# A change to a kernel

A Trainium2 kernel in Tile for eight cores. Each change is traced through the code before it is run; then its result is given, and at the end why.

## The inputs

From the reference program:

~~~python
D_MODEL = 1024
BATCH = 1
SEQ = 256
DEPTH = 1
HG_HEADS = 4
HG_DK = 128
HG_DV = 128
HG_W = HG_HEADS * HG_DV
HG_CHUNK = 64
HG_F_MIN = 1e-6
DA_HEADS = 4
DA_DQK = 64
DA_DV = 2 * DA_DQK
DA_W = DA_HEADS * DA_DV
DA_QBLOCK = 128
MASK_VALUE = -1e30
RW_HEADS = 8
RW_DH = 64
RW_W = RW_HEADS * RW_DH
RW_LORA_W = 64
RW_LORA_A = 64
RW_LORA_G = 128
RW_IN_SIZES = (RW_W, RW_W, RW_W, RW_LORA_W, RW_LORA_A, RW_LORA_G)
RW_IN_W = 1792
RW_GN_EPS = 64e-5
IN_SIZES = (HG_HEADS * HG_DK, HG_HEADS * HG_DK, HG_W, HG_W,
            DA_HEADS * 2 * DA_DQK, DA_HEADS * 2 * DA_DQK, DA_W, RW_IN_W)
IN_W = 5376
N_BRANCH = 3
MIX_W = HG_W + DA_W + RW_W
N_EXPERTS = 16
N_GROUPS = 4
EXPERTS_PER_GROUP = 4
TOP_K = 2
D_EXPERT = 512
ALPHA = (2.0 * DEPTH) ** 0.25
BETA = (8.0 * DEPTH) ** -0.25
LN_EPS = 1e-5
RMS_EPS = 1e-6
kernel_name = "hybrid_hgrn2_diffattn_rwkv7_groupmoe_deepnorm"
_drawn_inputs = setup_float32
def setup_float32(seed: int = 0) -> dict:
    key = jax.random.key(0)
    ks = iter(jax.random.split(key, 40))
    L, D = DEPTH, D_MODEL
    def nrm(shape, std):
        return std * jax.random.normal(next(ks), shape, jnp.float32)
    return {
        "x": nrm((BATCH, SEQ, D), 1.0),
        "c": nrm((BATCH, D), 1.0),
        "w_ada": nrm((L, D, 6 * D), 0.5 * D ** -0.5),
        "b_ada": nrm((L, 6 * D), 0.02),
        "w_in": nrm((L, D, IN_W), D ** -0.5),
        "hg_lb_logits": nrm((L, HG_HEADS * HG_DK), 1.0),
        "hg_norm_g": 1.0 + nrm((L, HG_DV), 0.02),
        "da_lambda": nrm((L, 4, DA_DQK), 0.1),
        "da_subln_g": 1.0 + nrm((L, DA_DV), 0.02),
        "rw_mu": jax.random.uniform(next(ks), (L, RW_IN_W), jnp.float32),
        "rw_w0": -1.0 + nrm((L, RW_W), 0.5),
        "rw_w_up": nrm((L, RW_LORA_W, RW_W), 0.1),
        "rw_a0": nrm((L, RW_W), 0.1),
        "rw_a_up": nrm((L, RW_LORA_A, RW_W), RW_LORA_A ** -0.5),
        "rw_g_up": nrm((L, RW_LORA_G, RW_W), RW_LORA_G ** -0.5),
        "rw_k_k": 0.85 + nrm((L, RW_W), 0.02),
        "rw_k_a": 1.0 + nrm((L, RW_W), 0.02),
        "rw_r_k": nrm((L, RW_HEADS, RW_DH), 0.1),
        "rw_gn_g": 1.0 + nrm((L, RW_W), 0.02),
        "rw_gn_b": nrm((L, RW_W), 0.02),
        "w_merge": nrm((L, N_BRANCH, D, D), D ** -0.5),
        "b_merge": nrm((L, N_BRANCH, D), 0.02),
        "w_branch": nrm((L, MIX_W, D), BETA * HG_W ** -0.5),
        "w_out": nrm((L, D, D), BETA * D ** -0.5),
        "ln_g": 1.0 + nrm((L, 2, D), 0.02),
        "ln_b": nrm((L, 2, D), 0.02),
        "w_router": nrm((D, N_EXPERTS), D ** -0.5),
        "router_bias": nrm((N_EXPERTS,), 0.01),
        "w_exp_gate": nrm((L, N_EXPERTS, D, D_EXPERT), D ** -0.5),
        "w_exp_up": nrm((L, N_EXPERTS, D, D_EXPERT), D ** -0.5),
        "w_exp_down": nrm((L, N_EXPERTS, D_EXPERT, D), BETA * D_EXPERT ** -0.5),
    }
def setup_float32(seed=0):
    import zlib
    import numpy as np
    out = dict(_drawn_inputs(seed))
    spreads = {}
    factors = {'hg_norm_g': 3.818,
     'da_lambda': 2.688,
     'da_subln_g': 3.991,
     'rw_k_k': 8.0,
     'rw_k_a': 3.735,
     'rw_gn_g': 8.0,
     'rw_gn_b': 8.0,
     'b_merge': 4.056}
    for name, (base, spread) in spreads.items():
        noise = np.random.default_rng([zlib.crc32(name.encode()), seed]).standard_normal(out[name].shape)
        drawn = base * np.exp(spread * noise) if base else spread * noise
        out[name] = __import__('jax').numpy.asarray(drawn.astype(out[name].dtype))
    for name, factor in factors.items():
        out[name] = (out[name] * factor).astype(out[name].dtype)
    return out
def setup_inputs():
    return {k: jnp.asarray(v).astype(jnp.bfloat16) for k, v in setup_float32(0).items()}
~~~

## The kernel

This version passes the check below. Parts that the changes do not touch are left out, as marked.

~~~python
import ml_dtypes
import numpy as np
import concourse.bass as bass
from concourse import mybir
BF = mybir.dt.bfloat16
F32 = mybir.dt.float32
ALU = mybir.AluOpType
ACTF = mybir.ActivationFunctionType
AX = mybir.AxisListType
GROUP = [list(range(8))]
ALPHA = 2.0 ** 0.25
KAPPA = float(np.exp(-0.5))
LEVELS = (64, 32, 16, 8, 4)
LN_EPS, RMS_EPS, GN_EPS, KK_EPS = 1e-5, 1e-6, 64e-5, 1e-12
NLF_MAX = float(-np.log(1e-6))
ECLIP = 1e15
def input_shard_spec():
    a8 = ("core_a", "core_b", "hbm")
    return {
        "w_merge": (None, None, None, a8),
        "b_merge": (None, None, a8),
        "w_branch": (None, None, a8),
# ... lines 23 to 35 left out
    }
def _common_table():
    s = np.arange(128)[:, None]
    t = np.arange(128)[None, :]
    parts = [np.eye(128)]
# ... lines 41 to 50 left out
    return np.concatenate([np.asarray(p, np.float32) for p in parts], axis=1).astype(ml_dtypes.bfloat16)
def _core_table():
    out = np.zeros((8, 128, 528), np.float32)
    i = np.arange(128)[:, None]
# ... lines 55 to 65 left out
def kernel(tc, ins, outs):
    nc = tc.nc
    V, S, G, T, SP = nc.vector, nc.scalar, nc.gpsimd, nc.tensor, nc.sync
    act = S.activation
    common = nc.inline_tensor(_common_table(), name="common_tab")
    percore = nc.inline_tensor(_core_table(), name="core_tab")
    dep = mybir.DependencyInfo(mybir.DependencyClass.Sync, mybir.DependencyReason.DATA)
    def after(i, j):
        tc.add_manual_dep(i.ins, j.ins.name, dep, reason="pace")
    with (
        tc.sbuf_pool(name="sb", bufs=1) as sb,
        tc.tile_pool(name="psum", bufs=8, space=bass.MemoryType.PSUM) as ps,
        nc.allow_low_precision("bf16 activations"),
        nc.allow_non_contiguous_dma("weight slices"),
    ):
        pools = [sb]
        phase1 = tc.sbuf_pool(name="phase1", bufs=1)
        phase2 = tc.sbuf_pool(name="phase2", bufs=1, reuse_waits="tile")
        keep = {}
        def hold(shape, dt, name):
            keep[name] = sb.tile(shape, dt, name=name)
        def st(shape, dt, name, tag=None):
            if name in keep:
                return keep[name]
            return pools[-1].tile(shape, dt, name=name, tag=tag or name)
# ... lines 91 to 93 left out
        for nm in ("pc", "npc", "omp", "mod", "modp"):
# ... lines 95 to 114 left out
        def pt(shape, dt, name):
            return ps.tile(shape, dt, name=name, tag="ps")
        S.add_instruction(mybir.InstLoadActFuncSet(act_func_set_id=6, name=nc.get_next_instruction_name(), engine=S.engine, ins=[], outs=[]))
        s1 = st([56, 128], BF, "s1")
        ctab = st([128, 1536], BF, "ctab")
        xt = st([128, 2, 1024], BF, "xt")
        wada1 = st([128, 8, 256], BF, "wada1")
        wada2 = st([128, 8, 512], BF, "wada2")
        s2 = st([48, 128], BF, "s2")
        G.memset(s2[:], 0.0)
        S.dma_start(out=s1[0:8, :], in_=ins["c"][0].rearrange("(k p) -> k p", p=128))
        S.dma_start(out=s1[8:56, :], in_=ins["b_ada"][0].rearrange("(k p) -> k p", p=128))
        S.dma_start(out=ctab[:, 0:128], in_=common[:, 0:128])
        pid = SP.partition_id()
        off256 = SP.snap(pid * 256)
        off512 = SP.snap(pid * 512)
        off128 = SP.snap((pid // 2) * 128)
        off64 = SP.snap(pid * 64)
        wav = ins["w_ada"][0].rearrange("(k p) c -> p k c", p=128)
        for q in range(2):
            SP.dma_start(out=wada1[:, 4 * q:4 * q + 4, :], in_=wav[:, 4 * q:4 * q + 4, bass.ds(off256, 256)])
        SP.dma_start(out=xt[:], in_=ins["x"][0].rearrange("(a p) d -> p a d", p=128))
        pv = V.partition_id()
        hv = V.snap((pv % 2) * 128)
        win = ins["w_in"]
        def wslice(dst, base, n, off):
            return SP.dma_start(out=dst, in_=win[0, :, bass.ds(off + base, n)].rearrange("(k p) c -> p k c", p=128))
        w_rk = st([128, 8, 128], BF, "w_rk")
        w_v = st([128, 8, 64], BF, "w_v")
        w_lo = st([128, 8, 256], BF, "w_lo")
        w_f = st([128, 8, 128], BF, "w_f")
        w_q = st([128, 8, 128], BF, "w_q")
        w_oiv = st([128, 8, 384], BF, "w_oiv")
        w_dq = st([128, 8, 128], BF, "w_dq")
        w_dk = st([128, 8, 128], BF, "w_dk")
        SP.dma_start(out=w_lo[:], in_=win[0, :, 5120:5376].rearrange("(k p) c -> p k c", p=128))
        wslice(w_rk[:, :, 0:64], 3584, 64, off64)
        wslice(w_rk[:, :, 64:128], 4096, 64, off64)
        wslice(w_v[:], 4608, 64, off64)
        S.dma_start(out=s2[0:16, :], in_=ins["ln_g"][0].rearrange("a (k p) -> (a k) p", p=128))
        S.dma_start(out=s2[16:32, :], in_=ins["ln_b"][0].rearrange("a (k p) -> (a k) p", p=128))
        S.dma_start(out=s2[32:35, :], in_=ins["b_merge"][0])
        S.dma_start(out=s2[35:37, :], in_=ins["rw_mu"][0, 1536:1792].rearrange("(a p) -> a p", p=128))
        for row, nm in ((39, "rw_w0"), (40, "rw_a0"), (41, "rw_k_k"), (42, "rw_k_a")):
            S.dma_start(out=s2[row:row + 1, 0:64], in_=ins[nm][0:1, :])
        S.dma_start(out=s2[43:44, 0:64], in_=ins["rw_r_k"][0, :, :])
        SP.dma_start(out=s2[37:38, 0:64], in_=ins["rw_mu"][0:1, bass.ds(off64, 64)])
        SP.dma_start(out=s2[37:38, 64:128], in_=ins["rw_mu"][0:1, bass.ds(off64 + 512, 64)])
        SP.dma_start(out=s2[38:39, 0:64], in_=ins["rw_mu"][0:1, bass.ds(off64 + 1024, 64)])
        wup = st([128, 2, 64], BF, "wup")
        G.memset(wup[:], 0.0)
        gup = st([128, 64], BF, "gup")
        S.dma_start(out=wup[0:64, 0, :], in_=ins["rw_w_up"][0])
        S.dma_start(out=wup[64:128, 1, :], in_=ins["rw_a_up"][0])
        S.dma_start(out=gup[:], in_=ins["rw_g_up"][0])
        SP.dma_start(out=ctab[:, 128:], in_=common[:, 128:])
        SP.dma_start(out=wada2[:], in_=wav[:, :, bass.ds(off512 + 2048, 512)])
        ktab = st([128, 528], BF, "ktab")
        SP.dma_start(out=ktab[:], in_=percore[bass.ds(pid, 1)].rearrange("o p c -> (o p) c"))
        wslice(w_f[:], 512, 128, off128)
        wslice(w_q[:], 0, 128, off128)
        wslice(w_oiv[:, :, 0:128], 1536, 128, off128)
        wslice(w_oiv[:, :, 128:256], 1024, 128, off128)
        wslice(w_dq[:], 2048, 128, off128)
        wslice(w_dk[:], 2560, 128, off128)
        wslice(w_oiv[:, :, 256:384], 3072, 128, off128)
        gng = st([128, 64], BF, "gng")
        gnb = st([128, 64], BF, "gnb")
        hng = st([128, 128], BF, "hng")
        dsg = st([128, 128], BF, "dsg")
        dlm = st([128, 256], BF, "dlm")
        SP.dma_start(out=gng[:], in_=ins["rw_gn_g"][0:1, :].to_broadcast([128, 64]))
        SP.dma_start(out=gnb[:], in_=ins["rw_gn_b"][0:1, :].to_broadcast([128, 64]))
        SP.dma_start(out=hng[:], in_=ins["hg_norm_g"][0:1, :].to_broadcast([128, 128]))
        SP.dma_start(out=dsg[:], in_=ins["da_subln_g"][0:1, :].to_broadcast([128, 128]))
        SP.dma_start(out=dlm[:], in_=ins["da_lambda"].rearrange("o a d -> o (a d)").to_broadcast([128, 256]))
        ident = ctab[:, 0:128]
        hgmask = ctab[:, 128:896].rearrange("p (l t) -> p l t", l=6)
        m2 = ctab[:, 896:1152].rearrange("p (a t) -> p a t", a=2)
        ml = ctab[:, 1152:1280]
# ... lines 195 to 197 left out
        ones_f = st([128, 128], F32, "ones_f")
# ... lines 199 to 215 left out
        def modulation(w, nj, base, name):
            m_ps = pt([128, nj, 2], F32, name + "_ps")
            for j in range(nj):
                for k in range(8):
                    T.matmul(m_ps[:, j, :], w[:, k, 128 * j:128 * j + 128], csil[:, k, :], start=k == 0, stop=k == 7)
            ml_ = st([128, nj], F32, name + "_l")
            V.tensor_reduce(ml_[:], m_ps[:], AX.X, ALU.add)
            mr_ = st([128, 8, nj], F32, name + "_r")
            with tc.collective(replica_groups=GROUP, shared_outs=[mr_[:]], sems=1) as cc:
                (rv,) = cc.sems
                inc = cc.remote_dma_broadcast_einops(mr_[:], ml_[:], remote_sem=rv, repeat="R p f -> S p R f")
                cc.wait_inc(rv, inc, acquire=[mr_[:]])
            sl = slice(base, base + 8 * nj)
            V.tensor_tensor(mod[:, sl], mr_[:].rearrange("p r j -> p (r j)"), cb[:, 8 + base:8 + base + 8 * nj], ALU.add)
            V.tensor_scalar(modp[:, sl], mod[:, sl], 1.0, None, ALU.add)
        xT = st([128, 8, 256], BF, "xT")
        for kk in range(2):
            xp = pt([128, 4, 256], BF, "xp")
            for b in range(4):
                k = 4 * kk + b
                for a in range(2):
                    T.transpose(xp[:, b, 128 * a:128 * a + 128], xt[:, a, 128 * k:128 * k + 128], ident)
            (V.tensor_copy if kk % 2 else S.copy)(xT[:, 4 * kk:4 * kk + 4, :], xp[:])
        modulation(wada1, 2, 0, "mod1")
        uf = st([128, 8, 256], F32, "uf")
        uh = st([128, 8, 384], BF, "uh")
        ul = st([128, 8, 384], BF, "ul")
        for k in range(8):
            V.tensor_scalar(uf[:, k, :], xT[:, k, :], modp[:, 8 + k:9 + k], mod[:, k:k + 1], ALU.mult, ALU.add)
            S.copy(uh[:, k, 128:384], uf[:, k, :])
            (G if k % 2 else V).tensor_tensor(ul[:, k, 128:384], uf[:, k, :], uh[:, k, 128:384], ALU.subtract)
        V.tensor_copy(uh[:, :, 0:128], uh[:, :, bass.ds(hv + 128, 128)])
        V.tensor_copy(ul[:, :, 0:128], ul[:, :, bass.ds(hv + 128, 128)])
        wm = st([128, 3, 8, 128], BF, "wm", "uf")
        SP.dma_start(out=wm[:], in_=ins["w_merge"][0].rearrange("b (k p) c -> p (b k) c", p=128))
        wb = st([128, 8, 128], BF, "wb")
        wbr = st([128, 8, 128], BF, "wbr")
        SP.dma_start(out=wb[:], in_=ins["w_branch"][0, 0:1024, :].rearrange("(k p) c -> p k c", p=128))
        rwb = ins["w_branch"][0, 1024:1536, :].rearrange("(k p) c -> p k c", p=64)
        SP.dma_start(out=wbr[0:64], in_=rwb)
        SP.dma_start(out=wbr[64:128], in_=rwb)
        wo = st([128, 8, 1024], BF, "wo")
        SP.dma_start(out=wo[:], in_=ins["w_out"][0].rearrange("(k p) c -> p k c", p=128))
        wr = st([128, 8, 16], BF, "wr")
        SP.dma_start(out=wr[:], in_=ins["w_router"].rearrange("(k p) e -> p k e", p=128))
        rbias = st([128, 16], BF, "rbias")
        SP.dma_start(out=rbias[:], in_=ins["router_bias"].rearrange("(o e) -> o e", o=1).to_broadcast([128, 16]))
        wg = [st([128, 8, 512], BF, "wg0"), None]
        wu = [st([128, 8, 512], BF, "wu0"), None]
        def load_gu(e):
            SP.dma_start(out=wg[e][:], in_=ins["w_exp_gate"][0, e].rearrange("(k p) c -> p k c", p=128))
            SP.dma_start(out=wu[e][:], in_=ins["w_exp_up"][0, e].rearrange("(k p) c -> p k c", p=128))
# ... lines 268 to 272 left out
        pc = st([128, 48], F32, "pc")
# ... lines 274 to 276 left out
        omp = st([128, 48], F32, "omp")
        V.tensor_scalar(omp[:], pc[:], -1.0, 1.0, ALU.mult, ALU.add)
        def mm8(o_, ws_, cols):
            for k in range(8):
                T.matmul(o_, ws_[k], uh[:, k, cols], start=k == 0, stop=False)
                T.matmul(o_, ws_[k], ul[:, k, cols], start=False, stop=k == 7)
        def proj(w, m, cols, name, out=None):
            p_ = pt([m, 256], F32, name) if out is None else out
            mm8(p_[:] if out is None else p_, [w[:, k, :] for k in range(8)], cols)
            return p_
        allc = slice(128, 384)
        def shift(p_, m, col, name, dst, parts=None):
            raw = st([m, 257], F32, name + "_raw")
            V.memset(raw[:, 0:1], 0.0)
            S.copy(raw[:, 1:257], p_[:])
            tmp = st([m, 256], F32, name + "_tmp")
            V.tensor_scalar(tmp[:], raw[:, 1:257], omp[0:m, col:col + 1], None, ALU.mult)
            for lo, hi, d in dst:
                V.scalar_tensor_tensor(d, raw[lo:hi, 0:256], pc[lo:hi, col:col + 1], tmp[lo:hi, :], ALU.mult, ALU.add)
        wa_ps = proj(w_lo[:, :, 0:128], 128, allc, "wa_ps")
        waT = st([128, 256], F32, "waT")
        shift(wa_ps, 128, 35, "wa", [(0, 128, waT[:])])
        gd_ps = proj(w_lo[:, :, 128:256], 128, allc, "gd_ps")
        gdT = st([128, 256], F32, "gdT")
        shift(gd_ps, 128, 36, "gd", [(0, 128, gdT[:])])
        rk_ps = proj(w_rk, 128, allc, "rk_ps")
        rT = st([64, 256], F32, "rT")
        kT = st([64, 256], F32, "kT")
        shift(rk_ps, 128, 37, "rk", [(0, 64, rT[:]), (64, 128, kT[:])])
        v_ps = proj(w_v, 64, allc, "v_ps")
        vT = st([64, 256], F32, "vT")
        shift(v_ps, 64, 38, "v", [(0, 64, vT[:])])
        modulation(wada2, 4, 16, "mod2")
        twb = st([128, 256], F32, "twb")
# ... lines 311 to 317 left out
        ya_ps = pt([64, 2, 256], F32, "ya_ps")
        wupf = st([128, 2, 64], F32, "wupf")
        G.tensor_copy(wupf[:], wup[:])
        gupf = st([128, 64], F32, "gupf")
        G.tensor_copy(gupf[:], gup[:])
        T.matmul(ya_ps[:, 0, :], wupf[:, 0, :], twb[:], start=True, stop=True)
        T.matmul(ya_ps[:, 1, :], wupf[:, 1, :], twb[:], start=True, stop=True)
        ya = st([64, 2, 256], F32, "ya")
        act(ya[:, 0, :], ya_ps[:, 0, :], ACTF.Exp, bias=npc[0:64, 39:40], scale=-1.0)
# ... lines 327 to 341 left out
        kkr = st([64, 256], F32, "kkr")
        V.tensor_scalar(kkr[:], kT[:], pc[0:64, 41:42], None, ALU.mult)
        kks = st([64, 256], F32, "kks")
        G.tensor_tensor(kks[:], kkr[:], kkr[:], ALU.mult)
        ss_ps = pt([64, 256], F32, "ss_ps")
        T.matmul(ss_ps[:], ones_f[0:64, 0:64], kks[:], start=True, stop=True)
        rn = st([64, 256], F32, "rn")
        V.tensor_scalar(rn[:], ss_ps[:], KK_EPS, None, ALU.max)
# ... lines 350 to 359 left out
        ar = st([64, 2, 2, 128], F32, "ar")
# ... lines 361 to 364 left out
        V.tensor_tensor(bk[:, 1, :], k2[:], en[:], ALU.mult)
        rkk = st([64, 256], F32, "rkk")
        V.scalar_tensor_tensor(rkk[:], rT[:], pc[0:64, 43:44], k2[:], ALU.mult, ALU.mult)
        gb_ps = pt([128, 2, 2, 128], F32, "gb_ps")
        gk_ps = pt([128, 2, 2, 128], F32, "gk_ps")
        n_ps = pt([128, 2, 128], F32, "n_ps")
        for c in range(2):
            cs = slice(128 * c, 128 * c + 128)
            rhs = ar[:, c].rearrange("p a t -> p (a t)")
            T.matmul(gb_ps[:, c].rearrange("p a t -> p (a t)"), bk[:, 0, cs], rhs, start=True, stop=True)
            T.matmul(n_ps[:, c, :], ar[:, c, 0, :], bk[:, 0, cs], start=True, stop=True)
            T.matmul(gk_ps[:, c].rearrange("p a t -> p (a t)"), bk[:, 1, cs], rhs, start=True, stop=True)
        gbm = st([128, 2, 128], BF, "gbm")
        grb = st([128, 2, 128], F32, "grb")
        gkm = st([128, 2, 2, 128], F32, "gkm")
        nm = st([128, 2, 128], BF, "nm")
# ... lines 381 to 383 left out
        for c in range(2):
            V.tensor_tensor(gkm[:, c], gk_ps[:, c], m2, ALU.mult)
            V.tensor_tensor(grb[:, c], gb_ps[:, c, 1], m2[:, 1], ALU.mult)
        tr_ps = pt([128, 4, 64], F32, "tr_ps")
        for c in range(2):
            T.transpose(tr_ps[:, c, :], vT[:, 128 * c:128 * c + 128], ident_f[0:64, 0:64])
        T.transpose(tr_ps[:, 2, :], bk[:, 0, 0:128], ident_f[0:64, 0:64])
        T.transpose(tr_ps[:, 3, :], bk[:, 1, 0:128], ident_f[0:64, 0:64])
        vtok = st([128, 4, 64], F32, "vtok")
        S.copy(vtok[:], tr_ps[:])
        mt_ps = [pt([128, 128], F32, "mt_ps%d" % c) for c in range(2)]
        mt = None
# ... lines 396 to 401 left out
        for j in range(1, 7):
            for c in range(2):
# ... lines 404 to 406 left out
                sq_ps = pt([128, 2, 128], F32, "sq_ps")
                T.matmul(sq_ps[:, 0, :], pnt[c], pn[c], start=True, stop=True)
                if j < 6:
                    T.matmul(sq_ps[:, 1, :], pn[c], pnt[c], start=True, stop=True)
# ... lines 411 to 416 left out
        for c in range(2):
            m_ = st([128, 128], F32, "mtf%d" % c)
            (V.tensor_copy if c else S.copy)(m_[:], mt_ps[c][:])
            mtf.append(m_)
        x_ps = pt([128, 2, 64], F32, "x_ps")
        w_ps = pt([128, 2, 64], F32, "w_ps")
        xs = st([128, 2, 64], F32, "xs")
        ws = st([128, 2, 64], F32, "ws")
        o_ps = pt([128, 2, 64], F32, "o_ps")
        s_ps = pt([64, 64], F32, "s_ps")
        T.matmul(x_ps[:, 0, :], gkm[:, 0, 0, :], vtok[:, 0, :], start=True, stop=True)
        S.copy(xs[:, 0, :], x_ps[:, 0, :])
        T.matmul(w_ps[:, 0, :], mtf[0][:], xs[:, 0, :], start=True, stop=True)
# ... lines 430 to 445 left out
        T.matmul(o_ps[:, 1, :], ar[:, 1, 1, :], s1s[:], start=False, stop=False)
        T.matmul(o_ps[:, 1, :], grb[:, 1, :], ws[:, 1, :], start=False, stop=True)
        eg = st([128, 256], F32, "eg")
        act(eg[:], gdT[:], ACTF.Exp, scale=-1.0)
        V.tensor_scalar(eg[:], eg[:], ECLIP, 1.0, ALU.min, ALU.add)
        act(eg[:], eg[:], ACTF.Ln)
        sgb = st([128, 256], F32, "sgb")
        act(sgb[:], eg[:], ACTF.Exp, scale=-1.0)
        g_ps = pt([128, 2, 65], F32, "g_ps")
        for c in range(2):
            T.matmul(g_ps[:, c, 0:64], sgb[:, 128 * c:128 * c + 128], gupf[:], start=True, stop=True)
            T.matmul(g_ps[:, c, 64:65], rkk[:, 128 * c:128 * c + 128], ones_f[0:64, 0:1], start=True, stop=True)
        gg = st([128, 2, 65], F32, "gg")
        S.copy(gg[:], g_ps[:])
        bst = st([128, 2, 6], F32, "bst")
        mv = st([128, 2, 2], F32, "mv")
# ... lines 462 to 464 left out
        grs = st([128, 2], F32, "grs")
# ... lines 466 to 468 left out
        on = st([128, 2, 64], F32, "on")
        orw = st([128, 2, 64], F32, "orw")
        for c in range(2):
            V.tensor_scalar(on[:, c, :], o_ps[:, c, :], mv[:, c, 0:1], grs[:, c:c + 1], ALU.subtract, ALU.mult)
        V.tensor_tensor(on[:], on[:], gng[:].unsqueeze(1).to_broadcast([128, 2, 64]), ALU.mult)
        V.tensor_tensor(on[:], on[:], gnb[:].unsqueeze(1).to_broadcast([128, 2, 64]), ALU.add)
        for c in range(2):
            V.scalar_tensor_tensor(on[:, c, :], vtok[:, c, :], gg[:, c, 64:65], on[:, c, :], ALU.mult, ALU.add)
        V.tensor_tensor(orw[:], on[:], gg[:, :, 0:64], ALU.mult)
        ownf = slice(0, 256)
        own = slice(0, 128)
        z_ps = proj(w_f, 128, ownf, "z_ps")
        ze = st([128, 256], F32, "ze")
# ... lines 482 to 508 left out
        iv2_ps = pt([128, 256], F32, "iv2_ps")
        for k in range(8):
            T.matmul(iv2_ps[:], uh[:, k, 128:256], w_oiv[:, k, 128:384], start=k == 0, stop=False)
            T.matmul(iv2_ps[:], ul[:, k, 128:256], w_oiv[:, k, 128:384], start=False, stop=k == 7)
        S.copy(ivb[:, 1, :], iv2_ps[:])
        hd = st([128, 6, 128], F32, "hd", "wada2")
        for l, hs in enumerate(LEVELS):
# ... lines 516 to 535 left out
        at = st([128, 7, 128], F32, "at", "xt")
# ... lines 537 to 572 left out
        dk_ps = proj(w_dk, 128, ownf, "dk_ps")
# ... lines 574 to 583 left out
        pe_ = st([128, 2, 256], F32, "pe_")
        sm = st([128, 2], F32, "sm")
# ... lines 586 to 588 left out
        V.tensor_tensor(sm[:, 1:2], sm[:, 1:2], lam[:], ALU.mult)
        p1 = st([128, 256], F32, "p1")
        G.tensor_scalar(p1[:], pe_[:, 1, :], sm[:, 1:2], None, ALU.mult)
        pb = st([128, 256], F32, "pb")
# ... lines 593 to 608 left out
        oda = st([128, 128], F32, "oda")
        V.scalar_tensor_tensor(oda[:], do_ps[:], dss[:], dsg[:], ALU.mult, ALU.mult)
        gt_ps = []
        gate = st([128, 3, 256], F32, "gate")
# ... lines 613 to 667 left out
        for d in range(8):
            for k in range(8):
                T.matmul(mix[:, d].rearrange("p l j -> p (l j)"), wo[:, k, 128 * d:128 * d + 128], mgR[:, k].rearrange("p l j -> p (l j)"), start=k == 0, stop=k == 7)
        def bc(col):
            return col.unsqueeze(2).to_broadcast([128, 8, 32])
        def norm(r_, name):
            act(r_[:, 1], r_[:, 0], ACTF.Square)
            rs_ = st([128, 2, 32], F32, name + "_rs")
# ... lines 676 to 709 left out
        V.tensor_scalar(x1o[:], x1o[:], ALPHA, None, ALU.mult)
        wrf = st([128, 8, 16], F32, "wrf")
        G.tensor_copy(wrf[:], wr[:])
        lg_ps = pt([32, 16], F32, "lg_ps")
# ... lines 714 to 759 left out
        for e in range(2):
            for m in range(4):
                gp = pt([128, 256], F32, "gp")
                up = pt([128, 256], F32, "up")
# ... lines 764 to 772 left out
        for d in range(8):
            yp = pt([128, 256], F32, "yp")
# ... lines 775 to 807 left out
        SP.dma_start(out=outs[0][0].rearrange("(r j) d -> j r d", j=32), in_=fR[:])
        phase2.__exit__(None, None, None)
~~~

## The check

Each version is built for the chip and then run in the instruction-level simulator with its race detector on. The run must end, and the outputs must be finite and agree with the reference within bounds. A version can fail by a data race, a semaphore race, a deadlock, NaN or inf, wrong values, a read of memory that it has not written, or a refusal by the build. The simulator fills memory that was never written with NaN and refuses most reads of bytes that still belong to an earlier tile. Tile gives a tile its slot at its first write; tiles of one tag take their slots in the order in which the code first writes them, while other ready work may be reordered; a deadlock over slots is found when the kernel is built. The race detector takes semaphore waits and drains, with what follows from them, as order. Queue order serves between TensorE's matmuls and transposes, except in the row-tile case below; on another engine it does not order a compute instruction's write after an earlier compute instruction's read, whatever the distance. It also counts as data races, when nothing orders them, two engines on one PSUM bank and 32-partition quadrant, reads included; two matmuls from different row tiles of one tiling mode into one bank and quadrant; and two Pool instructions in which different Q7 cores both read or both write the same 16 partitions, the cores being counted from each operand's start partition. A wait on an engine's compute instruction covers its earlier compute instructions. Most reads of SBUF or PSUM bytes last written under another tensor's name are refused, padding included.

## Change 1, to the kernel above

~~~diff
--- before.py
+++ after.py
@@ -74,7 +74,7 @@
         tc.add_manual_dep(i.ins, j.ins.name, dep, reason="pace")
     with (
         tc.sbuf_pool(name="sb", bufs=1) as sb,
-        tc.tile_pool(name="psum", bufs=8, space=bass.MemoryType.PSUM) as ps,
+        tc.tile_pool(name="psum", bufs=4, space=bass.MemoryType.PSUM) as ps,
         nc.allow_low_precision("bf16 activations"),
         nc.allow_non_contiguous_dma("weight slices"),
     ):
@@ -114,6 +114,8 @@
         pools.append(phase1.__enter__())
         def pt(shape, dt, name):
             return ps.tile(shape, dt, name=name, tag="ps")
+        def pw(shape, dt, name):
+            return ps.tile(shape, dt, name=name, tag="pw")
         S.add_instruction(mybir.InstLoadActFuncSet(act_func_set_id=6, name=nc.get_next_instruction_name(), engine=S.engine, ins=[], outs=[]))
         s1 = st([56, 128], BF, "s1")
         ctab = st([128, 1536], BF, "ctab")
@@ -121,25 +123,9 @@
         wada1 = st([128, 8, 256], BF, "wada1")
         wada2 = st([128, 8, 512], BF, "wada2")
         s2 = st([48, 128], BF, "s2")
-        G.memset(s2[:], 0.0)
-        S.dma_start(out=s1[0:8, :], in_=ins["c"][0].rearrange("(k p) -> k p", p=128))
-        S.dma_start(out=s1[8:56, :], in_=ins["b_ada"][0].rearrange("(k p) -> k p", p=128))
-        S.dma_start(out=ctab[:, 0:128], in_=common[:, 0:128])
-        pid = SP.partition_id()
-        off256 = SP.snap(pid * 256)
-        off512 = SP.snap(pid * 512)
-        off128 = SP.snap((pid // 2) * 128)
-        off64 = SP.snap(pid * 64)
-        wav = ins["w_ada"][0].rearrange("(k p) c -> p k c", p=128)
-        for q in range(2):
-            SP.dma_start(out=wada1[:, 4 * q:4 * q + 4, :], in_=wav[:, 4 * q:4 * q + 4, bass.ds(off256, 256)])
-        SP.dma_start(out=xt[:], in_=ins["x"][0].rearrange("(a p) d -> p a d", p=128))
-        pv = V.partition_id()
-        hv = V.snap((pv % 2) * 128)
-        win = ins["w_in"]
-        def wslice(dst, base, n, off):
-            return SP.dma_start(out=dst, in_=win[0, :, bass.ds(off + base, n)].rearrange("(k p) c -> p k c", p=128))
-        w_rk = st([128, 8, 128], BF, "w_rk")
+        wup = st([128, 2, 64], BF, "wup")
+        gup = st([128, 64], BF, "gup")
+        w_rk = st([128, 8, 2, 64], BF, "w_rk")
         w_v = st([128, 8, 64], BF, "w_v")
         w_lo = st([128, 8, 256], BF, "w_lo")
         w_f = st([128, 8, 128], BF, "w_f")
@@ -147,47 +133,41 @@
         w_oiv = st([128, 8, 384], BF, "w_oiv")
         w_dq = st([128, 8, 128], BF, "w_dq")
         w_dk = st([128, 8, 128], BF, "w_dk")
+        ktab = st([128, 528], BF, "ktab")
+        V.memset(s2[:], 0.0)
+        V.memset(wup[:], 0.0)
+        S.dma_start(out=s1[0:8, :], in_=ins["c"][0].rearrange("(k p) -> k p", p=128))
+        S.dma_start(out=ctab[:, 0:128], in_=common[:, 0:128])
+        S.dma_start(out=s1[8:56, :], in_=ins["b_ada"][0].rearrange("(k p) -> k p", p=128))
+        pid = SP.partition_id()
+        off256 = SP.snap(pid * 256)
+        off512 = SP.snap(pid * 512)
+        off128 = SP.snap((pid // 2) * 128)
+        off64 = SP.snap(pid * 64)
+        wav = ins["w_ada"][0].rearrange("(k p) c -> p k c", p=128)
+        SP.dma_start(out=wada1[:], in_=wav[:, :, bass.ds(off256, 256)])
+        SP.dma_start(out=xt[:], in_=ins["x"][0].rearrange("(a p) d -> p a d", p=128))
+        pv = V.partition_id()
+        hv = V.snap((pv % 2) * 128)
+        win = ins["w_in"]
+        def wslice(dst, base, n, off):
+            return SP.dma_start(out=dst, in_=win[0, :, bass.ds(off + base, n)].rearrange("(k p) c -> p k c", p=128))
         SP.dma_start(out=w_lo[:], in_=win[0, :, 5120:5376].rearrange("(k p) c -> p k c", p=128))
-        wslice(w_rk[:, :, 0:64], 3584, 64, off64)
-        wslice(w_rk[:, :, 64:128], 4096, 64, off64)
+        for j in range(2):
+            SP.dma_start(out=w_rk[:, :, j, :], in_=win[0, :, bass.ds(off64 + 3584 + 512 * j, 64)].rearrange("(k p) c -> p k c", p=128))
         wslice(w_v[:], 4608, 64, off64)
-        S.dma_start(out=s2[0:16, :], in_=ins["ln_g"][0].rearrange("a (k p) -> (a k) p", p=128))
-        S.dma_start(out=s2[16:32, :], in_=ins["ln_b"][0].rearrange("a (k p) -> (a k) p", p=128))
-        S.dma_start(out=s2[32:35, :], in_=ins["b_merge"][0])
-        S.dma_start(out=s2[35:37, :], in_=ins["rw_mu"][0, 1536:1792].rearrange("(a p) -> a p", p=128))
+        SP.dma_start(out=s2[35:37, :], in_=ins["rw_mu"][0, 1536:1792].rearrange("(a p) -> a p", p=128))
+        SP.dma_start(out=s2[37:38, :].rearrange("o (a q) -> o a q", a=2), in_=ins["rw_mu"][0:1, 0:1024].rearrange("o (a q) -> o a q", a=2)[:, :, bass.ds(off64, 64)])
+        SP.dma_start(out=s2[38:39, 0:64], in_=ins["rw_mu"][0:1, bass.ds(off64 + 1024, 64)])
         for row, nm in ((39, "rw_w0"), (40, "rw_a0"), (41, "rw_k_k"), (42, "rw_k_a")):
-            S.dma_start(out=s2[row:row + 1, 0:64], in_=ins[nm][0:1, :])
-        S.dma_start(out=s2[43:44, 0:64], in_=ins["rw_r_k"][0, :, :])
-        SP.dma_start(out=s2[37:38, 0:64], in_=ins["rw_mu"][0:1, bass.ds(off64, 64)])
-        SP.dma_start(out=s2[37:38, 64:128], in_=ins["rw_mu"][0:1, bass.ds(off64 + 512, 64)])
-        SP.dma_start(out=s2[38:39, 0:64], in_=ins["rw_mu"][0:1, bass.ds(off64 + 1024, 64)])
-        wup = st([128, 2, 64], BF, "wup")
-        G.memset(wup[:], 0.0)
-        gup = st([128, 64], BF, "gup")
-        S.dma_start(out=wup[0:64, 0, :], in_=ins["rw_w_up"][0])
-        S.dma_start(out=wup[64:128, 1, :], in_=ins["rw_a_up"][0])
-        S.dma_start(out=gup[:], in_=ins["rw_g_up"][0])
-        SP.dma_start(out=ctab[:, 128:], in_=common[:, 128:])
-        SP.dma_start(out=wada2[:], in_=wav[:, :, bass.ds(off512 + 2048, 512)])
-        ktab = st([128, 528], BF, "ktab")
-        SP.dma_start(out=ktab[:], in_=percore[bass.ds(pid, 1)].rearrange("o p c -> (o p) c"))
-        wslice(w_f[:], 512, 128, off128)
-        wslice(w_q[:], 0, 128, off128)
-        wslice(w_oiv[:, :, 0:128], 1536, 128, off128)
-        wslice(w_oiv[:, :, 128:256], 1024, 128, off128)
-        wslice(w_dq[:], 2048, 128, off128)
-        wslice(w_dk[:], 2560, 128, off128)
-        wslice(w_oiv[:, :, 256:384], 3072, 128, off128)
-        gng = st([128, 64], BF, "gng")
-        gnb = st([128, 64], BF, "gnb")
-        hng = st([128, 128], BF, "hng")
-        dsg = st([128, 128], BF, "dsg")
-        dlm = st([128, 256], BF, "dlm")
-        SP.dma_start(out=gng[:], in_=ins["rw_gn_g"][0:1, :].to_broadcast([128, 64]))
-        SP.dma_start(out=gnb[:], in_=ins["rw_gn_b"][0:1, :].to_broadcast([128, 64]))
-        SP.dma_start(out=hng[:], in_=ins["hg_norm_g"][0:1, :].to_broadcast([128, 128]))
-        SP.dma_start(out=dsg[:], in_=ins["da_subln_g"][0:1, :].to_broadcast([128, 128]))
-        SP.dma_start(out=dlm[:], in_=ins["da_lambda"].rearrange("o a d -> o (a d)").to_broadcast([128, 256]))
+            SP.dma_start(out=s2[row:row + 1, 0:64], in_=ins[nm][0:1, :])
+        SP.dma_start(out=s2[43:44, 0:64], in_=ins["rw_r_k"][0, :, :])
+        SP.dma_start(out=wup[0:64, 0, :], in_=ins["rw_w_up"][0])
+        SP.dma_start(out=wup[64:128, 1, :], in_=ins["rw_a_up"][0])
+        SP.dma_start(out=s2[32:35, :], in_=ins["b_merge"][0])
+        SP.dma_start(out=s2[0:16, :], in_=ins["ln_g"][0].rearrange("a (k p) -> (a k) p", p=128))
+        SP.dma_start(out=s2[16:32, :], in_=ins["ln_b"][0].rearrange("a (k p) -> (a k) p", p=128))
+        SP.dma_start(out=gup[:], in_=ins["rw_g_up"][0])
         ident = ctab[:, 0:128]
         hgmask = ctab[:, 128:896].rearrange("p (l t) -> p l t", l=6)
         m2 = ctab[:, 896:1152].rearrange("p (a t) -> p a t", a=2)
@@ -213,13 +193,14 @@
         V.tensor_tensor(csil[:, :, 1], ce[:], csil[:, :, 0], ALU.subtract)
         mod = st([128, 48], F32, "mod")
         modp = st([128, 48], F32, "modp")
+        modl_inst = []
         def modulation(w, nj, base, name):
             m_ps = pt([128, nj, 2], F32, name + "_ps")
             for j in range(nj):
                 for k in range(8):
                     T.matmul(m_ps[:, j, :], w[:, k, 128 * j:128 * j + 128], csil[:, k, :], start=k == 0, stop=k == 7)
             ml_ = st([128, nj], F32, name + "_l")
-            V.tensor_reduce(ml_[:], m_ps[:], AX.X, ALU.add)
+            modl_inst.append(V.tensor_reduce(ml_[:], m_ps[:], AX.X, ALU.add))
             mr_ = st([128, 8, nj], F32, name + "_r")
             with tc.collective(replica_groups=GROUP, shared_outs=[mr_[:]], sems=1) as cc:
                 (rv,) = cc.sems
@@ -237,15 +218,41 @@
                     T.transpose(xp[:, b, 128 * a:128 * a + 128], xt[:, a, 128 * k:128 * k + 128], ident)
             (V.tensor_copy if kk % 2 else S.copy)(xT[:, 4 * kk:4 * kk + 4, :], xp[:])
         modulation(wada1, 2, 0, "mod1")
+        gated = [
+            SP.dma_start(out=ctab[:, 128:], in_=common[:, 128:]),
+            wslice(w_f[:], 512, 128, off128),
+            wslice(w_q[:], 0, 128, off128),
+            wslice(w_oiv[:, :, 0:128], 1536, 128, off128),
+            wslice(w_oiv[:, :, 128:256], 1024, 128, off128),
+            SP.dma_start(out=ktab[:], in_=percore[bass.ds(pid, 1)].rearrange("o p c -> (o p) c")),
+            wslice(w_dq[:], 2048, 128, off128),
+            wslice(w_dk[:], 2560, 128, off128),
+            wslice(w_oiv[:, :, 256:384], 3072, 128, off128),
+        ]
+        gng = st([128, 64], BF, "gng")
+        gnb = st([128, 64], BF, "gnb")
+        hng = st([128, 128], BF, "hng")
+        dsg = st([128, 128], BF, "dsg")
+        dlm = st([128, 256], BF, "dlm")
+        SP.dma_start(out=gng[:], in_=ins["rw_gn_g"][0:1, :].to_broadcast([128, 64]))
+        SP.dma_start(out=gnb[:], in_=ins["rw_gn_b"][0:1, :].to_broadcast([128, 64]))
+        SP.dma_start(out=hng[:], in_=ins["hg_norm_g"][0:1, :].to_broadcast([128, 128]))
+        SP.dma_start(out=dsg[:], in_=ins["da_subln_g"][0:1, :].to_broadcast([128, 128]))
+        SP.dma_start(out=dlm[:], in_=ins["da_lambda"].rearrange("o a d -> o (a d)").to_broadcast([128, 256]))
+        SP.dma_start(out=wada2[:], in_=wav[:, :, bass.ds(off512 + 2048, 512)])
+        for g_ in gated:
+            after(g_, modl_inst[0])
         uf = st([128, 8, 256], F32, "uf")
-        uh = st([128, 8, 384], BF, "uh")
-        ul = st([128, 8, 384], BF, "ul")
+        uh = st([128, 8, 386], BF, "uh")
+        ul = st([128, 8, 386], BF, "ul")
+        G.memset(uh[:, :, 128:130], 0.0)
+        G.memset(ul[:, :, 128:130], 0.0)
         for k in range(8):
             V.tensor_scalar(uf[:, k, :], xT[:, k, :], modp[:, 8 + k:9 + k], mod[:, k:k + 1], ALU.mult, ALU.add)
-            S.copy(uh[:, k, 128:384], uf[:, k, :])
-            (G if k % 2 else V).tensor_tensor(ul[:, k, 128:384], uf[:, k, :], uh[:, k, 128:384], ALU.subtract)
-        V.tensor_copy(uh[:, :, 0:128], uh[:, :, bass.ds(hv + 128, 128)])
-        V.tensor_copy(ul[:, :, 0:128], ul[:, :, bass.ds(hv + 128, 128)])
+            S.copy(uh[:, k, 130:386], uf[:, k, :])
+            (G if k in (1, 4, 6) else V).tensor_tensor(ul[:, k, 130:386], uf[:, k, :], uh[:, k, 130:386], ALU.subtract)
+        V.tensor_copy(uh[:, :, 0:128], uh[:, :, bass.ds(hv + 130, 128)])
+        V.tensor_copy(ul[:, :, 0:128], ul[:, :, bass.ds(hv + 130, 128)])
         wm = st([128, 3, 8, 128], BF, "wm", "uf")
         SP.dma_start(out=wm[:], in_=ins["w_merge"][0].rearrange("b (k p) c -> p (b k) c", p=128))
         wb = st([128, 8, 128], BF, "wb")
@@ -280,33 +287,33 @@
             for k in range(8):
                 T.matmul(o_, ws_[k], uh[:, k, cols], start=k == 0, stop=False)
                 T.matmul(o_, ws_[k], ul[:, k, cols], start=False, stop=k == 7)
+        def proj2(o_, w):
+            for cols, half_ in ((slice(0, 128), 0), (slice(130, 258), 1)):
+                mm8(o_[:, 128 * half_:128 * half_ + 128], [w[:, k, :] for k in range(8)], cols)
         def proj(w, m, cols, name, out=None):
-            p_ = pt([m, 256], F32, name) if out is None else out
+            p_ = pw([m, 257], F32, name) if out is None else out
             mm8(p_[:] if out is None else p_, [w[:, k, :] for k in range(8)], cols)
             return p_
-        allc = slice(128, 384)
-        def shift(p_, m, col, name, dst, parts=None):
-            raw = st([m, 257], F32, name + "_raw")
-            V.memset(raw[:, 0:1], 0.0)
-            S.copy(raw[:, 1:257], p_[:])
+        allc = slice(130, 386)
+        shc = slice(129, 386)
+        def shift(p_, m, col, name, dst):
             tmp = st([m, 256], F32, name + "_tmp")
-            V.tensor_scalar(tmp[:], raw[:, 1:257], omp[0:m, col:col + 1], None, ALU.mult)
+            act(tmp[:], p_[:, 1:257], ACTF.Copy, scale=omp[0:m, col:col + 1])
             for lo, hi, d in dst:
-                V.scalar_tensor_tensor(d, raw[lo:hi, 0:256], pc[lo:hi, col:col + 1], tmp[lo:hi, :], ALU.mult, ALU.add)
-        wa_ps = proj(w_lo[:, :, 0:128], 128, allc, "wa_ps")
+                V.scalar_tensor_tensor(d, p_[lo:hi, 0:256], pc[lo:hi, col:col + 1], tmp[lo:hi, :], ALU.mult, ALU.add)
+        wa_ps = proj(w_lo[:, :, 0:128], 128, shc, "wa_ps")
         waT = st([128, 256], F32, "waT")
         shift(wa_ps, 128, 35, "wa", [(0, 128, waT[:])])
-        gd_ps = proj(w_lo[:, :, 128:256], 128, allc, "gd_ps")
+        gd_ps = proj(w_lo[:, :, 128:256], 128, shc, "gd_ps")
         gdT = st([128, 256], F32, "gdT")
         shift(gd_ps, 128, 36, "gd", [(0, 128, gdT[:])])
-        rk_ps = proj(w_rk, 128, allc, "rk_ps")
+        rk_ps = proj(w_rk[:].rearrange("p k a q -> p k (a q)"), 128, shc, "rk_ps")
         rT = st([64, 256], F32, "rT")
         kT = st([64, 256], F32, "kT")
         shift(rk_ps, 128, 37, "rk", [(0, 64, rT[:]), (64, 128, kT[:])])
-        v_ps = proj(w_v, 64, allc, "v_ps")
+        v_ps = proj(w_v, 64, shc, "v_ps")
         vT = st([64, 256], F32, "vT")
         shift(v_ps, 64, 38, "v", [(0, 64, vT[:])])
-        modulation(wada2, 4, 16, "mod2")
         twb = st([128, 256], F32, "twb")
         ew = st([64, 256], F32, "ew")
         act(ew[:], waT[0:64, :], ACTF.Exp, scale=-2.0)
@@ -315,11 +322,11 @@
         act(ew[:], ew[:], ACTF.Exp, scale=-1.0)
         V.tensor_scalar(twb[0:64, :], ew[:], 2.0, -1.0, ALU.mult, ALU.add)
         V.tensor_copy(twb[64:128, :], waT[64:128, :])
-        ya_ps = pt([64, 2, 256], F32, "ya_ps")
+        ya_ps = pw([64, 2, 256], F32, "ya_ps")
         wupf = st([128, 2, 64], F32, "wupf")
-        G.tensor_copy(wupf[:], wup[:])
+        V.tensor_copy(wupf[:], wup[:])
         gupf = st([128, 64], F32, "gupf")
-        G.tensor_copy(gupf[:], gup[:])
+        V.tensor_copy(gupf[:], gup[:])
         T.matmul(ya_ps[:, 0, :], wupf[:, 0, :], twb[:], start=True, stop=True)
         T.matmul(ya_ps[:, 1, :], wupf[:, 1, :], twb[:], start=True, stop=True)
         ya = st([64, 2, 256], F32, "ya")
@@ -342,8 +349,8 @@
         kkr = st([64, 256], F32, "kkr")
         V.tensor_scalar(kkr[:], kT[:], pc[0:64, 41:42], None, ALU.mult)
         kks = st([64, 256], F32, "kks")
-        G.tensor_tensor(kks[:], kkr[:], kkr[:], ALU.mult)
-        ss_ps = pt([64, 256], F32, "ss_ps")
+        act(kks[:], kkr[:], ACTF.Square)
+        ss_ps = pw([64, 256], F32, "ss_ps")
         T.matmul(ss_ps[:], ones_f[0:64, 0:64], kks[:], start=True, stop=True)
         rn = st([64, 256], F32, "rn")
         V.tensor_scalar(rn[:], ss_ps[:], KK_EPS, None, ALU.max)
@@ -365,14 +372,17 @@
         V.tensor_tensor(bk[:, 1, :], k2[:], en[:], ALU.mult)
         rkk = st([64, 256], F32, "rkk")
         V.scalar_tensor_tensor(rkk[:], rT[:], pc[0:64, 43:44], k2[:], ALU.mult, ALU.mult)
-        gb_ps = pt([128, 2, 2, 128], F32, "gb_ps")
-        gk_ps = pt([128, 2, 2, 128], F32, "gk_ps")
-        n_ps = pt([128, 2, 128], F32, "n_ps")
+        gb_ps = pw([128, 2, 2, 128], F32, "gb_ps")
+        gk_ps = pw([128, 2, 2, 128], F32, "gk_ps")
+        n_ps = pw([128, 2, 128], F32, "n_ps")
         for c in range(2):
             cs = slice(128 * c, 128 * c + 128)
             rhs = ar[:, c].rearrange("p a t -> p (a t)")
             T.matmul(gb_ps[:, c].rearrange("p a t -> p (a t)"), bk[:, 0, cs], rhs, start=True, stop=True)
             T.matmul(n_ps[:, c, :], ar[:, c, 0, :], bk[:, 0, cs], start=True, stop=True)
+        for c in range(2):
+            cs = slice(128 * c, 128 * c + 128)
+            rhs = ar[:, c].rearrange("p a t -> p (a t)")
             T.matmul(gk_ps[:, c].rearrange("p a t -> p (a t)"), bk[:, 1, cs], rhs, start=True, stop=True)
         gbm = st([128, 2, 128], BF, "gbm")
         grb = st([128, 2, 128], F32, "grb")
@@ -384,14 +394,32 @@
         for c in range(2):
             V.tensor_tensor(gkm[:, c], gk_ps[:, c], m2, ALU.mult)
             V.tensor_tensor(grb[:, c], gb_ps[:, c, 1], m2[:, 1], ALU.mult)
-        tr_ps = pt([128, 4, 64], F32, "tr_ps")
+        tr_ps = pw([128, 4, 64], F32, "tr_ps")
         for c in range(2):
             T.transpose(tr_ps[:, c, :], vT[:, 128 * c:128 * c + 128], ident_f[0:64, 0:64])
         T.transpose(tr_ps[:, 2, :], bk[:, 0, 0:128], ident_f[0:64, 0:64])
         T.transpose(tr_ps[:, 3, :], bk[:, 1, 0:128], ident_f[0:64, 0:64])
         vtok = st([128, 4, 64], F32, "vtok")
         S.copy(vtok[:], tr_ps[:])
-        mt_ps = [pt([128, 128], F32, "mt_ps%d" % c) for c in range(2)]
+        eg = st([128, 256], F32, "eg")
+        act(eg[:], gdT[:], ACTF.Exp, scale=-1.0)
+        V.tensor_scalar(eg[:], eg[:], ECLIP, 1.0, ALU.min, ALU.add)
+        act(eg[:], eg[:], ACTF.Ln)
+        sgb = st([128, 256], F32, "sgb")
+        act(sgb[:], eg[:], ACTF.Exp, scale=-1.0)
+        g_ps = pw([128, 2, 65], F32, "g_ps")
+        for c in range(2):
+            T.matmul(g_ps[:, c, 0:64], sgb[:, 128 * c:128 * c + 128], gupf[:], start=True, stop=True)
+            T.matmul(g_ps[:, c, 64:65], rkk[:, 128 * c:128 * c + 128], ones_f[0:64, 0:1], start=True, stop=True)
+        gg = st([128, 2, 65], F32, "gg")
+        S.copy(gg[:], g_ps[:])
+        gsc = st([128, 2, 64], F32, "gsc")
+        gof = st([128, 2, 64], F32, "gof")
+        V.tensor_tensor(gsc[:], gg[:, :, 0:64], gng[:].unsqueeze(1).to_broadcast([128, 2, 64]), ALU.mult)
+        for c in range(2):
+            V.scalar_tensor_tensor(gof[:, c, :], vtok[:, c, :], gg[:, c, 64:65], gnb[:], ALU.mult, ALU.add)
+        V.tensor_tensor(gof[:], gof[:], gg[:, :, 0:64], ALU.mult)
+        mt_ps = [pw([128, 128], F32, "mt_ps%d" % c) for c in range(2)]
         mt = None
         pn = [nm[:, c, :] for c in range(2)]
         pnt = [gbm[:, c, :] for c in range(2)]
@@ -404,7 +432,7 @@
                 m_ = st([128, 128], BF, "mts%d_%d" % (c, j), "mts%d_%d" % (c, j % 2))
                 (V.tensor_copy if c else S.copy)(m_[:], mt_ps[c][:])
                 mts[c] = m_
-                sq_ps = pt([128, 2, 128], F32, "sq_ps")
+                sq_ps = pw([128, 2, 128], F32, "sq_ps")
                 T.matmul(sq_ps[:, 0, :], pnt[c], pn[c], start=True, stop=True)
                 if j < 6:
                     T.matmul(sq_ps[:, 1, :], pn[c], pnt[c], start=True, stop=True)
@@ -418,12 +446,12 @@
             m_ = st([128, 128], F32, "mtf%d" % c)
             (V.tensor_copy if c else S.copy)(m_[:], mt_ps[c][:])
             mtf.append(m_)
-        x_ps = pt([128, 2, 64], F32, "x_ps")
-        w_ps = pt([128, 2, 64], F32, "w_ps")
+        x_ps = pw([128, 2, 64], F32, "x_ps")
+        w_ps = pw([128, 2, 64], F32, "w_ps")
         xs = st([128, 2, 64], F32, "xs")
         ws = st([128, 2, 64], F32, "ws")
-        o_ps = pt([128, 2, 64], F32, "o_ps")
-        s_ps = pt([64, 64], F32, "s_ps")
+        o_ps = pw([128, 2, 64], F32, "o_ps")
+        s_ps = pw([64, 64], F32, "s_ps")
         T.matmul(x_ps[:, 0, :], gkm[:, 0, 0, :], vtok[:, 0, :], start=True, stop=True)
         S.copy(xs[:, 0, :], x_ps[:, 0, :])
         T.matmul(w_ps[:, 0, :], mtf[0][:], xs[:, 0, :], start=True, stop=True)
@@ -445,18 +473,6 @@
         T.matmul(o_ps[:, 1, :], gkm[:, 1, 1, :], vtok[:, 1, :], start=True, stop=False)
         T.matmul(o_ps[:, 1, :], ar[:, 1, 1, :], s1s[:], start=False, stop=False)
         T.matmul(o_ps[:, 1, :], grb[:, 1, :], ws[:, 1, :], start=False, stop=True)
-        eg = st([128, 256], F32, "eg")
-        act(eg[:], gdT[:], ACTF.Exp, scale=-1.0)
-        V.tensor_scalar(eg[:], eg[:], ECLIP, 1.0, ALU.min, ALU.add)
-        act(eg[:], eg[:], ACTF.Ln)
-        sgb = st([128, 256], F32, "sgb")
-        act(sgb[:], eg[:], ACTF.Exp, scale=-1.0)
-        g_ps = pt([128, 2, 65], F32, "g_ps")
-        for c in range(2):
-            T.matmul(g_ps[:, c, 0:64], sgb[:, 128 * c:128 * c + 128], gupf[:], start=True, stop=True)
-            T.matmul(g_ps[:, c, 64:65], rkk[:, 128 * c:128 * c + 128], ones_f[0:64, 0:1], start=True, stop=True)
-        gg = st([128, 2, 65], F32, "gg")
-        S.copy(gg[:], g_ps[:])
         bst = st([128, 2, 6], F32, "bst")
         mv = st([128, 2, 2], F32, "mv")
         for c in range(2):
@@ -469,15 +485,13 @@
         on = st([128, 2, 64], F32, "on")
         orw = st([128, 2, 64], F32, "orw")
         for c in range(2):
-            V.tensor_scalar(on[:, c, :], o_ps[:, c, :], mv[:, c, 0:1], grs[:, c:c + 1], ALU.subtract, ALU.mult)
-        V.tensor_tensor(on[:], on[:], gng[:].unsqueeze(1).to_broadcast([128, 2, 64]), ALU.mult)
-        V.tensor_tensor(on[:], on[:], gnb[:].unsqueeze(1).to_broadcast([128, 2, 64]), ALU.add)
-        for c in range(2):
-            V.scalar_tensor_tensor(on[:, c, :], vtok[:, c, :], gg[:, c, 64:65], on[:, c, :], ALU.mult, ALU.add)
-        V.tensor_tensor(orw[:], on[:], gg[:, :, 0:64], ALU.mult)
+            V.scalar_tensor_tensor(on[:, c, :], o_ps[:, c, :], mv[:, c, 0:1], gsc[:, c, :], ALU.subtract, ALU.mult)
+        for c in range(2):
+            V.scalar_tensor_tensor(orw[:, c, :], on[:, c, :], grs[:, c:c + 1], gof[:, c, :], ALU.mult, ALU.add)
         ownf = slice(0, 256)
         own = slice(0, 128)
-        z_ps = proj(w_f, 128, ownf, "z_ps")
+        z_ps = pt([128, 256], F32, "z_ps")
+        proj2(z_ps, w_f)
         ze = st([128, 256], F32, "ze")
         act(ze[:], z_ps[:], ACTF.Exp, scale=-1.0)
         V.tensor_scalar(ze[:], ze[:], ECLIP, 1.0, ALU.min, ALU.add)
@@ -508,10 +522,10 @@
         V.tensor_tensor(ogs[:], ogs[:], hng[:], ALU.mult)
         iv2_ps = pt([128, 256], F32, "iv2_ps")
         for k in range(8):
-            T.matmul(iv2_ps[:], uh[:, k, 128:256], w_oiv[:, k, 128:384], start=k == 0, stop=False)
-            T.matmul(iv2_ps[:], ul[:, k, 128:256], w_oiv[:, k, 128:384], start=False, stop=k == 7)
+            T.matmul(iv2_ps[:], uh[:, k, 130:258], w_oiv[:, k, 128:384], start=k == 0, stop=False)
+            T.matmul(iv2_ps[:], ul[:, k, 130:258], w_oiv[:, k, 128:384], start=False, stop=k == 7)
         S.copy(ivb[:, 1, :], iv2_ps[:])
-        hd = st([128, 6, 128], F32, "hd", "wada2")
+        hd = st([128, 6, 128], F32, "hd")
         for l, hs in enumerate(LEVELS):
             nb = 64 // hs
             cv = hc[:, 0:128].rearrange("p (n b) -> p n b", b=2 * hs)
@@ -570,7 +584,8 @@
         G.memset(dqb[:], 0.0)
         S.copy(dqb[0:64, 0, :], dq_ps[0:64, :])
         V.tensor_copy(dqb[64:128, 1, :], dq_ps[64:128, :])
-        dk_ps = proj(w_dk, 128, ownf, "dk_ps")
+        dk_ps = pt([128, 256], F32, "dk_ps")
+        proj2(dk_ps, w_dk)
         dkb = st([128, 256], F32, "dkb")
         S.copy(dkb[:], dk_ps[:])
         sc_ps = pt([128, 2, 256], F32, "sc_ps")
@@ -588,7 +603,7 @@
         V.reciprocal(sm[:], sm[:])
         V.tensor_tensor(sm[:, 1:2], sm[:, 1:2], lam[:], ALU.mult)
         p1 = st([128, 256], F32, "p1")
-        G.tensor_scalar(p1[:], pe_[:, 1, :], sm[:, 1:2], None, ALU.mult)
+        act(p1[:], pe_[:, 1, :], ACTF.Copy, scale=sm[:, 1:2])
         pb = st([128, 256], F32, "pb")
         V.scalar_tensor_tensor(pb[:], pe_[:, 0, :], sm[:, 0:1], p1[:], ALU.mult, ALU.subtract)
         pT_ps = pt([128, 2, 128], F32, "pT_ps")
@@ -608,6 +623,7 @@
         V.tensor_scalar(dss[:], dss[:], 1.0 - (0.8 - 0.6), None, ALU.mult)
         oda = st([128, 128], F32, "oda")
         V.scalar_tensor_tensor(oda[:], do_ps[:], dss[:], dsg[:], ALU.mult, ALU.mult)
+        modulation(wada2, 4, 16, "mod2")
         gt_ps = []
         gate = st([128, 3, 256], F32, "gate")
         for b in range(3):
@@ -709,7 +725,7 @@
             cc.wait_inc(rv, inc, acquire=[uR[:]])
         V.tensor_scalar(x1o[:], x1o[:], ALPHA, None, ALU.mult)
         wrf = st([128, 8, 16], F32, "wrf")
-        G.tensor_copy(wrf[:], wr[:])
+        V.tensor_copy(wrf[:], wr[:])
         lg_ps = pt([32, 16], F32, "lg_ps")
         for k in range(8):
             T.matmul(lg_ps[:], u2f[:, k, :], wrf[:, k, :], start=k == 0, stop=k == 7)
@@ -760,7 +776,7 @@
         for e in range(2):
             for m in range(4):
                 gp = pt([128, 256], F32, "gp")
-                up = pt([128, 256], F32, "up")
+                up = pw([128, 256], F32, "up")
                 for k in range(8):
                     T.matmul(gp[:], wg[e][:, k, 128 * m:128 * m + 128], uR[:, :, k, :], start=k == 0, stop=k == 7)
                 for k in range(8):
@@ -771,7 +787,7 @@
                 G.tensor_tensor(hT[:, e, m, :], sg[:], cbr[:, e, :], ALU.mult)
         ys = st([128, 8, 8, 32], BF, "ys")
         for d in range(8):
-            yp = pt([128, 256], F32, "yp")
+            yp = (pw if d % 2 else pt)([128, 256], F32, "yp")
             for e in range(2):
                 for m in range(4):
                     T.matmul(yp[:], wd[:, e, m, 128 * d:128 * d + 128], hT[:, e, m, :], start=e == 0 and m == 0, stop=e == 1 and m == 3)
~~~

### Trace

1. The hunks in order.
 - PSUM pool: `bufs=8` becomes 4. `pw` adds tag "pw" beside tag "ps".
 - Loads: `w_rk` becomes [128,8,2,64]. The memsets of `s2` and `wup` go to Vector, many S loads go to SP, and `wada1` becomes one DMA.
 - `modulation` records its reduce. Nine loads are gated on `modl_inst[0]`, and the broadcasts and `wada2` move later.
 - `uh`/`ul` grow to 386 columns, with zeros in 128:130. The token base moves to 130.
 - `proj` makes a [m,257] "pw" tile, `proj2` is new, and `shift` reads PSUM directly.
 - The "mod2" call moves behind `oda`.
 - G copies go to V, and `kks` and `p1` go to ScalarE.
 - The gk matmuls get their own loop.
 - The `eg`..`gg` block moves up, with new `gsc` and `gof`. The group norm is refactored.
 - `z_ps` and `dk_ps` use `proj2`, and `iv2_ps` reads 130:258. `hd` loses tag "wada2".
 - `up` and odd `yp` use "pw".

2. PSUM capacity. Two tags of four slots make 8 banks, and the PSUM page gives 8 banks of 2 KiB. The largest tiles, `gb_ps` [128,2,2,128] F32, fill 2048 bytes. [m,257] F32 is 1028 bytes. Every tile fits one bank.

3. Can the "pw" slots lock? First writes run wa, gd, rk, v, which fills four. ya needs wa's slot, and its readers are `tmp` on ScalarE and the `scalar_tensor_tensor`. Neither depends on ya, so the slot frees. Next come ss, gb, n, gk and tr. The gb readers (`gbm`, `grb`) and gk readers (`gkm`) stand before g, so g gets a slot. `gg` copies g out without needing mt.

4. The doubling loop holds mt0 and mt1. Trip j=1 adds sq for c=0 and sq for c=1, four in all. The trip j=2 sq waits for the j=1 sq to be read, and the printed part shows only `mt_ps` persisting. At j=6 it is the same, with only `sq_ps[:, 0]` written as before. Then `mtf` copies release both mt tiles. x, w, o and s take the four slots together, exactly four. Later "pw" tiles are up and yp, which are drained per trip. Lines 411-416 and 430-445 are partly unseen. The printed lines produce no cycle.

5. "ps" slots. Visible ones: xp, m_ps, z, iv2, dq, dk, sc, pT, do, gt. Each visible one is read shortly after it is written. `gt_ps` may hold three tiles at once, and its companions are in lines 613-667, left out. No printed line needs a fifth live tile.

6. The gates. `after(g_, modl_inst[0])` makes each load wait for the first reduce. Does that reduce need a gated load? It needs `m_ps`, from `wada1` and `csil`, fed by `s1`. Those DMAs stand earlier and ungated. The transposes need `xt` and `ctab[:, 0:128]`, also ungated. No cycle follows.

7. Is `ctab[:, 128:]` read before its later load? The printed readers are the `m2` multiplies and the views, and making a view reads nothing. Lines 195-215 are partly left out. `ktab`, `gng`, `gnb`, `dlm` have no printed reader before the new position.

8. Memset then DMA on `s2`: rows 35-43 and 0-34 are written by SP after `V.memset`, and Tile tracks the overlap. Row 37 is viewed as [1,2,64]. Its source is `rw_mu` 0:1024 split into two 512s at `off64`, which equals old offsets off64 and off64+512. `w_rk` j=0 reads 3584 and j=1 reads 4096, as before. The rearranged view gives r in partitions 0-63 and k in 64-127.

9. Columns. `hv` is 0 or 128, so the dynamic copy reads 130:258 or 258:386, inside 386. `shc` is 129:386, which is 257 columns. Column 129 is zero from the G memset in both `uh` and `ul`, so p_[:,0] = 0. Token 0 therefore has predecessor 0, as `raw[:, 0:1]` gave. p_[:,1:257] is the current token and p_[:,0:256] the previous one, so the values match. The matmul has N=257, under 512.

10. PSUM readers in `shift`: ScalarE reads the bank, then VectorE reads the same bank. VectorE needs `tmp`, which that ScalarE instruction writes, so the reads are ordered. Each Vector instruction has one PSUM tensor input. `pc` and `tmp` start at partition 64 together with p_ for k. The Copy with a [P,1] scale is within the ScalarE page's scale-and-bias form.

11. `proj` width: does any call pass a 256- or 128-column slice without `out`? The printed ones, wa, gd, rk and v, all use `shc`. `z_ps` and `dk_ps` moved off `proj`. A hidden call with `allc` could mismatch, but none is printed. `allc` itself was updated to 130:386.

12. `proj2`: half 0 runs 16 matmuls to its stop, then half 1 starts in the same bank. The later start clears the written bits of the bank, not the data. Half 0 accumulates no more, so its sums survive. Columns 0:128 and 130:258 correspond to old 0:256.

13. Group norm. Old: ((o−m)·rs·γ + β + v·b)·g. New: (o−m)·(g·γ)·rs + (v·b + β)·g, the same. `gsc` and `gof` are written by Vector before use, and Tile supplies the waits. `gg` column 64 comes from `g_ps`, whose operands `rkk`, `gupf` and `sgb` all exist before the new place. The moved `eg` block reads `gdT`, written by `shift`.

14. Moved "mod2". It reads `wada2`, so `hd` may no longer share that tag with bufs=1. The diff gives `hd` its own tag, which closes that hazard. mod columns 16:48 have no printed reader in between. `csil` and the pool likely stay open at `oda`. Its receive buffer has its own tag.

15. Space: `hd` adds 3072 bytes, `gsc` and `gof` 1024, `uh`/`ul` 64. Four `_raw` tiles of 1028 bytes leave, so net growth is near zero.

16. Pool work: new memsets and `ul` at k = 1, 4, 6 all start at partition 0, so each Q7 core keeps its own 16 partitions. `kks` as Square is a filler-type function and the kernel already uses Square in `norm`.

17. Weighing. No printed line fails. The riskiest new access is the 257-column read of column 129, closed by `G.memset(uh[:, :, 128:130], 0.0)` and its `ul` twin. The remaining risk is slot pressure on the four "ps" banks in unseen lines. The forecast is a pass.

Verdict before the run: it passes the check (chance of passing: 80 in 100).

### Result

The version passed the check.

## Why change 1 passed

A near version deadlocked:

~~~text
concourse.bass_interp.DeadlockException: Deadlock detected!
Tile hd_749 (needed by I-750, InstTensorTensor from kernel.py::532) is waiting for a slot of tag 'wada2' of pool 'phase1' (bufs=1); all of that tag's slots are held by wada2_133.
If the tiles on a line above must be live at the same time, raise bufs= for their tag or give some of them another tag.
Core 0, ins I-756, InstActivation from kernel.py::535 deadlocked waiting for instruction I-753, InstTensorTensor from kernel.py::532 to complete in instruction I-756
Core 0, ins I-756, InstActivation from kernel.py::535 deadlocked waiting for instruction I-750, InstTensorTensor from kernel.py::532 to complete in instruction I-756
[cut]
~~~

From that version to this one:

~~~diff
--- before.py
+++ after.py
@@ -526,5 +526,5 @@
             T.matmul(iv2_ps[:], ul[:, k, 130:258], w_oiv[:, k, 128:384], start=False, stop=k == 7)
         S.copy(ivb[:, 1, :], iv2_ps[:])
-        hd = st([128, 6, 128], F32, "hd", "wada2")
+        hd = st([128, 6, 128], F32, "hd")
         for l, hs in enumerate(LEVELS):
             nb = 64 // hs
~~~

The easiest place to break was the slot under `hd`. The old kernel wrote `hd = st([128, 6, 128], F32, "hd", "wada2")` safely, because `modulation(wada2, 4, 16, "mod2")`, the last printed reader of `wada2`, stood before `twb`, long before `hd`. The change moves that call behind `oda`, so `wada2` is still to be read by code that stands after the first write of `hd`. `phase1` has `bufs=1`, so under a shared tag `hd` could get its slot only after the mod2 matmuls had run, and the message shows that they had not.

The passing version writes `hd = st([128, 6, 128], F32, "hd")`, which gives `hd` its own slot. The near version differs only there. Its message says `hd_749`, needed by I-750, waits for a slot of tag 'wada2' held by `wada2_133`, and I-756 waits for I-750.

The rest of the cycle is cut. Likely it closes through PSUM: the mod2 matmuls write `m_ps` of tag "ps", whose first write must follow those of the "ps" tiles created between `hd` and that call, and some of these depend on `hd`. The deciding rule, one slot per `bufs=1` tag with first writes in code order, comes from the stated Tile rules and the message. A deadlock found in the build leaves no program, so nothing reaches a chip.

The trace in hindsight. Step 14 decided it: `wada2` is now read late, and the separate `hd` tag closes the hazard. It did not trace the cycle through the "ps" order.

Step 5 is false in its list: "Visible ones: xp, m_ps, z, iv2, dq, dk, sc, pT, do, gt" leaves out `lg_ps`, `gp` and the even `yp`, which also use `pt`.

Steps 4, 5 and 7 leaned on left-out lines. Step 14 guessed that `phase1` is still open at `oda`, since its exit is not printed. Step 15 recounts to 3072 + 1024 + 64 - 4112 = 48 bytes per partition before padding; with each `_raw` tile padded from 1028 to 1056 bytes it is a net saving of 64, so its "near zero" holds.

The pass settles, for the build and simulator, the doubts over four slots per PSUM tag, the gated loads and hidden `proj` callers.

To carry over. When a reader of a tile is moved later in the code, check every later tile that reuses its tag in a `bufs=1` pool, and whether the moved reader can run before that tile's first write.
